# A change to a kernel

A Trainium2 kernel in Tile for eight cores. Each change is traced through the code before it is run; then its result is given, and at the end why.

## The inputs

From the reference program:

~~~python
D_MODEL = 1024
BATCH = 1
SEQ = 256
DEPTH = 2
HEAD_DIM = 64
D_MIX = D_MODEL
N_HEADS_TOTAL = D_MIX // HEAD_DIM
N_HEADS_DIL = N_HEADS_TOTAL // 2
N_LRU_BLOCKS = N_HEADS_TOTAL // 4
N_HEADS_SB = N_HEADS_TOTAL // 4
W_DIL = N_HEADS_DIL * HEAD_DIM
W_LRU = N_LRU_BLOCKS * HEAD_DIM
W_SB = N_HEADS_SB * HEAD_DIM
D_IN = 4 * W_DIL + 2 * W_LRU + 4 * W_SB
ROPE_DIM = HEAD_DIM // 4
ROPE_THETA = 500000.0
DILATED_PATTERNS = ((128, 1), (512, 4), (2048, 16))
CONV_WIDTH = 4
LRU_C = 8.0
Q_BLOCK = 128
EPS = 1e-6
kernel_name = 'hybrid_dilated_rglru_stickbreaking'
_drawn_inputs = setup_float32
def setup_float32(seed: int = 0) -> dict:
    key = jax.random.key(0)
    ks = jax.random.split(key, 13)
    f32 = jnp.float32
    x = jax.random.normal(ks[0], (BATCH, SEQ, D_MODEL), f32)
    norm_gain = 1.0 + 0.02 * jax.random.normal(ks[1], (DEPTH, D_MODEL), f32)
    w_in = jax.random.normal(ks[2], (DEPTH, D_MODEL, D_IN), f32) * D_MODEL ** -0.5
    conv_w = jax.random.normal(ks[3], (DEPTH, CONV_WIDTH, W_LRU), f32) * CONV_WIDTH ** -0.5
    conv_b = 0.01 * jax.random.normal(ks[4], (DEPTH, W_LRU), f32)
    gate_a_w = jax.random.normal(ks[5], (DEPTH, N_LRU_BLOCKS, HEAD_DIM, HEAD_DIM), f32) * HEAD_DIM ** -0.5
    gate_a_b = 0.01 * jax.random.normal(ks[6], (DEPTH, N_LRU_BLOCKS, HEAD_DIM), f32)
    gate_x_w = jax.random.normal(ks[7], (DEPTH, N_LRU_BLOCKS, HEAD_DIM, HEAD_DIM), f32) * HEAD_DIM ** -0.5
    gate_x_b = 0.01 * jax.random.normal(ks[8], (DEPTH, N_LRU_BLOCKS, HEAD_DIM), f32)
    u = jax.random.uniform(ks[9], (DEPTH, W_LRU), f32, minval=0.9, maxval=0.999)
    a0 = u ** (1.0 / LRU_C)
    lru_lambda = jnp.log(a0) - jnp.log1p(-a0)
    w_out = jax.random.normal(ks[10], (DEPTH, D_MIX, D_MODEL), f32) * D_MIX ** -0.5
    final_gain = 1.0 + 0.02 * jax.random.normal(ks[11], (D_MODEL,), f32)
    return {'x': x, 'norm_gain': norm_gain, 'w_in': w_in, 'conv_w': conv_w, 'conv_b': conv_b,
            'gate_a_w': gate_a_w, 'gate_a_b': gate_a_b, 'gate_x_w': gate_x_w, 'gate_x_b': gate_x_b,
            'lru_lambda': lru_lambda, 'w_out': w_out, 'final_gain': final_gain}
def setup_float32(seed=0):
    import zlib
    import numpy as np
    out = dict(_drawn_inputs(seed))
    spreads = {}
    factors = {'norm_gain': 4.688,
     'conv_b': 3.54,
     'gate_a_b': 29.979,
     'gate_x_b': 26.581,
     'final_gain': 8.008}
    for name, (base, spread) in spreads.items():
        noise = np.random.default_rng([zlib.crc32(name.encode()), seed]).standard_normal(out[name].shape)
        drawn = base * np.exp(spread * noise) if base else spread * noise
        out[name] = __import__('jax').numpy.asarray(drawn.astype(out[name].dtype))
    for name, factor in factors.items():
        out[name] = (out[name] * factor).astype(out[name].dtype)
    return out
def setup_inputs():
    return {k: jnp.asarray(v).astype(jnp.bfloat16) for k, v in setup_float32(0).items()}
~~~

## The kernel

This version passes the check below.

~~~python
import numpy as np
import ml_dtypes
from concourse import mybir
import concourse.bass as bass
from concourse.libnrt import PhysicalAddress
from concourse.replica_groups import get_dma_mask_from_physical, logical_to_physical_core_id
BF = mybir.dt.bfloat16
F32 = mybir.dt.float32
HF = mybir.dt.float16
AF = mybir.ActivationFunctionType
ALU = mybir.AluOpType
AX = mybir.AxisListType
ET = mybir.EngineType
NEG = -30000.0
EPS = 1e-6
LOW = -43.0
A0, B0, L0, G0, V0, NC = 0, 128, 256, 384, 512, 608
CORES = ("core_a", "core_b", "hbm")
PAIR = ("core_a", "core_b")
GROUPS = [list(range(8))]
def input_shard_spec():
    return {
        "w_out": (None, None, CORES),
        "conv_w": (None, None, PAIR),
        "conv_b": (None, PAIR),
        "gate_a_w": (None, PAIR, None, "hbm"),
        "gate_a_b": (None, PAIR, "hbm"),
        "gate_x_w": (None, PAIR, None, "hbm"),
        "gate_x_b": (None, PAIR, "hbm"),
        "lru_lambda": (None, CORES),
        "final_gain": (CORES,),
    }
def _tables():
    bf = ml_dtypes.bfloat16
    q = np.arange(128)[:, None]
    k = np.arange(128)[None, :]
    def logc(delta):
        c = ((delta >= 0) & (delta <= 128)).astype(np.float64)
        c += (delta >= 0) & (delta % 4 == 0)
        c += (delta >= 0) & (delta % 16 == 0)
        v = np.where(c > 0, np.log(np.maximum(c, 1)), NEG)
        return v
    cb = np.stack([logc(q - k), logc(128 + q - k), logc(q - k)], axis=1).astype(np.float16)
    pos = np.arange(256, dtype=np.float64)
    inv = 500000.0 ** (-np.arange(0, 16, 2, dtype=np.float64) / 16)
    ang = inv[:, None] * pos[None, :]
    s = 8.0 ** -0.5
    c16 = np.concatenate([np.cos(ang), np.cos(ang)], 0) * s
    s16 = np.concatenate([-np.sin(ang), np.sin(ang)], 0) * s
    rope = np.concatenate([c16, s16, 0 * s16, s16], 0).astype(np.float32)
    sel = np.zeros((8, 64, 32))
    for r in range(8):
        for j in range(32):
            sel[r, (r % 2) * 32 + j, j] = 1.0
    return cb, rope, sel.astype(bf)
def flat(ap):
    return ap.rearrange("p a b -> p (a b)")
def kernel(tc, ins, outs):
    nc = tc.nc
    out = outs[0]
    x_d, w_d, wo_d = ins["x"], ins["w_in"], ins["w_out"]
    cb_np, rope_np, sel_np = _tables()
    cb_d = nc.inline_tensor(cb_np, name="cb")
    rope_d = nc.inline_tensor(rope_np, name="rope")
    sel_d = nc.inline_tensor(sel_np, name="sel")
    V, S, P, T = nc.vector, nc.scalar, nc.gpsimd, nc.tensor
    with tc.sbuf_pool(name="sb", bufs=1) as sb, tc.psum_pool(name="ps", bufs=1) as ps, \
            nc.allow_non_contiguous_dma(reason="small parameter loads"), \
            tc.manual_schedule(engines={ET.PE, ET.Activation, ET.DVE, ET.SP, ET.Pool}):
        def tl(shape, dt, name):
            return sb.tile(shape, dt, name=name)
        def pt(shape, tag, dt=F32):
            return ps.tile(shape, dt, tag=tag, name=tag)
        xn = tl([128, 2, 1024], BF, "xn")
        ng = tl([8, 128], BF, "ng")
        gw = tl([64, 2, 96], BF, "gw")
        gbt = tl([128, 2], BF, "gbt")
        bcol = tl([128, 2], F32, "bcol")
        bx = tl([64, 2], F32, "bx")
        gwd = tl([64, 2, 3, 2, 32], BF, "gwd")
        cw = tl([64, 2, 4], BF, "cw")
        cvb = tl([64, 2], BF, "cvb")
        lam = tl([64, 2], BF, "lam")
        S.preload_act_table_set("natural_log_exp_and_others")
        for c, eng in ((0, nc.sync), (512, nc.sync)):
            eng.dma_start(out=xn[:, :, c:c + 512], in_=x_d[0].rearrange("(t p) d -> p t d", p=128)[:, :, c:c + 512])
        nc.scalar.dma_start(out=ng[:], in_=ins["norm_gain"][0, :].rearrange("(k p) -> k p", p=128))
        nc.scalar.dma_start(out=cvb[:], in_=ins["conv_b"][:, :].rearrange("l c -> c l"))
        pid = nc.sync.partition_id()
        pair = pid >> 1
        w = [tl([128, 8, NC], BF, f"w{l}") for l in range(2)]
        wo = [tl([128, 8, 128], BF, f"wo{l}") for l in range(2)]
        def wload(l, c0, n, src):
            nc.sync.dma_start(
                out=w[l][:, :, c0:c0 + n],
                in_=w_d[l].rearrange("(k p) e -> p k e", p=128)[:, :, bass.ds(src, n)])
        def wload_qk(l):
            wload(l, A0, 64, pid * 64)
            wload(l, B0, 64, pid * 64 + 512)
        def wload_gates(l):
            wload(l, G0, 64, pid * 64 + 1536)
            wload(l, G0 + 64, 32, pid * 32 + 2304)
            wload(l, G0 + 96, 32, pid * 32 + 3328)
        def wload_v(l):
            wload(l, V0 + 64, 32, pid * 32 + 3072)
            wload(l, V0, 64, pid * 64 + 1024)
        def wload_x(l):
            wload(l, L0, 64, pair * 64 + 2048)
        def wload_qs(l):
            wload(l, A0 + 64, 64, pair * 64 + 2560)
        def wload_ks(l):
            wload(l, B0 + 64, 64, pair * 64 + 2816)
        def woload(l):
            nc.sync.dma_start(out=wo[l][0:64, :, :], in_=wo_d[l, 0:512, :].rearrange("(r p) e -> p r e", p=64))
            nc.sync.dma_start(out=wo[l][64:96, :, :], in_=wo_d[l, 512:768, :].rearrange("(r p) e -> p r e", p=32))
            nc.sync.dma_start(out=wo[l][96:128, :, :], in_=wo_d[l, 768:1024, :].rearrange("(r p) e -> p r e", p=32))
        xs_nat = tl([128, 2, 128], BF, "xs_nat")
        hgb = tl([128, 1], BF, "hgb")
        wload_qk(0)
        nc.sync.dma_start(out=gw[:, 0, 64:96], in_=sel_d[bass.ds(pid, 1), :, :].rearrange("a i o -> i (a o)"))
        wload_x(0)
        wload_qs(0)
        wload_ks(0)
        wload_gates(0)
        wload_v(0)
        nc.sync.dma_start(out=xs_nat[:], in_=x_d[0].rearrange("(t p) d -> p t d", p=128)[:, :, bass.ds(pid * 128, 128)])
        nc.sync.dma_start(out=hgb[:], in_=ins["norm_gain"][1, bass.ds(pid * 128, 128)].rearrange("(p a) -> p a", a=1))
        woload(0)
        wload_x(1)
        wload_qk(1)
        wload_qs(1)
        wload_gates(1)
        cwf = tl([64, 2, 4], F32, "cwf")
        xl = [tl([64, 259], HF, f"xl{l}") for l in range(2)]
        wc = [tl([64, 4, 96], BF, f"wc{l}") for l in range(2)]
        def prep_conv(l, eng):
            for j in range(4):
                eng.tensor_scalar(wc[l][:, j, :], gw[:, l, :], cwf[:, l, j:j + 1], None, ALU.mult)
        def prep_rot(l, c):
            dst = L0 + (64 if c == A0 else 96)
            P.tensor_copy(w[l][:, :, dst:dst + 8], w[l][:, :, c + 8:c + 16])
            P.tensor_copy(w[l][:, :, dst + 8:dst + 16], w[l][:, :, c:c + 8])
        zer = tl([128, 256], HF, "zer")
        V.memset(zer[:], 0.0)
        for l in range(2):
            V.memset(w[l][:, :, L0 + 80:L0 + 96], 0.0)
            V.memset(w[l][:, :, L0 + 112:L0 + 128], 0.0)
        gen = tl([128, 8, 128], HF, "gen")
        V.memset(gen[:, 0, :], 0.0)
        for l in range(2):
            V.memset(xl[l][:, 0:3], 0.0)
        P.affine_select(out=gen[:, 0, :], in_=gen[:, 0, :], pattern=[[-1, 128]], base=0, channel_multiplier=1, compare_op=ALU.not_equal, fill=1.0)
        rope = tl([128, 2, 256], F32, "rope")
        V.memset(rope[:, 0, :], 8.0 ** -0.5)
        V.memset(rope[:, 1, :], 0.0)
        P.dma_start(out=gw[:, :, 0:32], in_=ins["gate_a_w"][:, 0, :, :].rearrange("l i o -> i l o"))
        P.dma_start(out=gw[:, :, 32:64], in_=ins["gate_x_w"][:, 0, :, :].rearrange("l i o -> i l o"))
        P.dma_start(out=cw[:], in_=ins["conv_w"][:, :, :].rearrange("l w c -> c l w"))
        P.dma_start(out=gbt[0:32, :], in_=ins["gate_a_b"][:, 0, :].rearrange("l c -> c l"))
        P.dma_start(out=gbt[64:96, :], in_=ins["gate_x_b"][:, 0, :].rearrange("l c -> c l"))
        P.dma_start(out=rope[0:16, 0, :], in_=rope_d[0:16, :])
        P.dma_start(out=rope[64:112, 1, :], in_=rope_d[16:64, :])
        prep_rot(0, A0)
        P.dma_start(out=lam[0:32, :], in_=ins["lru_lambda"][:, :].rearrange("l c -> c l"))
        prep_rot(0, B0)
        cb = tl([128, 3, 128], HF, "cbt")
        P.dma_start(out=cb[:], in_=cb_d[:, :, :])
        P.tensor_copy(cwf[:], cw[:])
        V.memset(gen[:, 1:4, :], 0.0)
        for i in (1, 3):
            P.affine_select(out=gen[:, i, :], in_=gen[:, i, :], pattern=[[1, 128]], base=0, channel_multiplier=-1, compare_op=ALU.is_gt, fill=NEG)
        V.memset(gen[:, 4, :], -1.0)
        P.affine_select(out=gen[:, 4, :], in_=gen[:, 4, :], pattern=[[-1, 128]], base=0, channel_multiplier=1, compare_op=ALU.is_ge, fill=0.0)
        V.memset(gen[:, 5, :], -1.0)
        V.memset(gen[:, 6:8, :], 0.0)
        shc = flat(gen[:, 6:8, :])
        P.affine_select(out=shc, in_=shc, pattern=[[-1, 256]], base=1, channel_multiplier=1, compare_op=ALU.not_equal, fill=1.0)
        ident, zmask, tri, mones = gen[:, 0, :], gen[:, 1:4, :], gen[:, 4, :], gen[:, 5, :]
        fg = tl([128, 128], BF, "fg")
        P.dma_start(out=fg[:], in_=ins["final_gain"][:].partition_broadcast(128))
        onesr = tl([128, 128], HF, "onesr")
        V.memset(onesr[:], 1.0)
        onec = tl([128, 1], BF, "onec")
        V.memset(onec[:], 1.0 / 1024)
        epst = tl([128, 1], F32, "epst")
        V.memset(epst[:], EPS)
        hight = tl([128, 1], F32, "hight")
        V.memset(hight[:], -LOW)
        dmy = pt([128, 256], "D")
        def dummy(n):
            for _ in range(n):
                T.matmul(dmy[:], zer[:, 0:128], zer[:], start=True, stop=True)
        dummy(18)
        hgain = tl([128, 1], F32, "hgain")
        lamf = tl([64, 2], F32, "lamf")
        le = tl([64, 2], F32, "le")
        lsl = tl([64, 2], F32, "lsl")
        ss = tl([128, 2, 2], F32, "ss")
        junk = tl([128, 512], BF, "junk")
        junk2 = tl([128, 512], BF, "junk2")
        for i in range(2):
            c = slice(i * 512, i * 512 + 512)
            S.activation(junk[:], xn[:, 0, c], AF.Square, accum_out=ss[:, i, 0:1])
            V.scalar_tensor_tensor(junk2[:], xn[:, 1, c], 1.0, xn[:, 1, c], ALU.mult, ALU.mult, accum_out=ss[:, i, 1:2])
        V.tensor_tensor(ss[:, 0, :], ss[:, 0, :], ss[:, 1, :], ALU.add)
        rs = tl([128, 2], F32, "rs")
        dr = tl([128, 2, 128], HF, "dr")
        S.activation(rs[:], ss[:, 0, :], AF.Ln, scale=1.0 / 1024, bias=epst[:])
        S.activation(rs[:], rs[:], AF.Exp, scale=-0.5)
        ngp = pt([128, 8], "m")
        ngT = tl([128, 8], F32, "ngT")
        T.matmul(ngp[:], ng[:], gen[0:8, 0, 0:8], start=True, stop=True)
        V.tensor_copy(ngT[:], ngp[:])
        for t in range(2):
            V.tensor_scalar(dr[:, t, :], ident, rs[:, t:t + 1], None, ALU.mult)
        dummy(2)
        hT = tl([128, 8, 256], HF, "hT")
        def trans(k):
            tp = pt([128, 256], ("tp1", "Z", "B", "A", "m", "G")[k % 6])
            for t in range(2):
                T.matmul(tp[:, t * 128:(t + 1) * 128], xn[:, t, k * 128:(k + 1) * 128], dr[:, t, :], start=(t == 0), stop=(t == 1))
            if k % 2 == 0:
                V.tensor_scalar(hT[:, k, :], tp[:], ngT[:, k:k + 1], None, ALU.mult)
            else:
                S.mul(hT[:, k, :], tp[:], ngT[:, k:k + 1])
        bps = []
        def prep_bias_pe(l):
            if l == 0:
                V.tensor_copy(gbt[32:64, :], gbt[0:32, :])
                V.tensor_copy(gbt[96:128, :], gbt[64:96, :])
            V.tensor_copy(gwd[:, l], gw[:, l, :].rearrange("p (g c) -> p g c", g=3).unsqueeze(2).to_broadcast([64, 3, 2, 32]))
            g = gwd[:, l].rearrange("p g a c -> p (g a c)")
            bp = pt([128, 2], "G")
            bps.append(bp)
            T.matmul(bp[:, 0:1], g[:, 0:128], cvb[:, l:l + 1], start=True, stop=True)
            T.matmul(bp[0:64, 1:2], g[:, 128:192], cvb[:, l:l + 1], start=True, stop=True)
        def prep_bias_add(l):
            bp = bps[l]
            V.tensor_tensor(bcol[:, l:l + 1], bp[:, 0:1], gbt[:, l:l + 1], ALU.add)
            V.tensor_copy(bx[:, l:l + 1], bp[0:64, 1:2])
        yall = [tl([128, 8, 256], HF, f"yall{l}") for l in range(2)]
        hall = tl([128, 2, 8, 128], BF, "hall")
        hg = tl([128, 256], BF, "hg")
        sqo = tl([128, 256], BF, "sqo")
        ssp = tl([128, 2], F32, "ssp")
        ssall = tl([128, 8, 2], F32, "ssall")
        finall = [tl([128, 8, 64], F32, f"finall{t}") for t in range(2)]
        fssall = [tl([128, 8, 1], F32, f"fssall{t}") for t in range(2)]
        hown = tl([128, 256], BF, "hown")
        for l in range(2):
            W = w[l]
            Y = yall[l]
            sends = tc.collective(replica_groups=GROUPS, shared_outs=[Y[:]], sems=3)
            ycc = sends.__enter__()
            def hk(k, t=None):
                if l == 0:
                    return hT[:, k, :] if t is None else hT[:, k, t * 128:(t + 1) * 128]
                return hall[:, :, k, :] if t is None else hall[:, t, k, :]
            def projT(tag, c0):
                p = pt([128, 256], tag)
                for k in range(8):
                    T.matmul(p[:], W[:, k, c0:c0 + 128], hk(k), start=(k == 0), stop=(k == 7))
                return p
            def half(p, c0, t):
                for k in range(8):
                    T.matmul(p[:, t * 128:(t + 1) * 128], W[:, k, c0:c0 + 128], hk(k, t), start=(k == 0 and t == 0), stop=(k == 7 and t == 1))
            gs = tl([128, 256], F32, f"gs{l}")
            eg = tl([128, 256], F32, f"eg{l}")
            sg = tl([128, 256], F32, f"sg{l}")
            eri = tl([128, 128], F32, f"eri{l}")
            qT = tl([128, 256], HF, f"qT{l}")
            kT = tl([128, 256], HF, f"kT{l}")
            tqk = tl([32, 2, 256], HF, f"tqk{l}")
            Cr, Sr, rbc, rtok = rope[:, 0, :], rope[:, 1, :], None, None
            if l == 0:
                pL = pt([128, 256], "L")
                def mmL(k):
                    T.matmul(pL[:], W[:, k, L0:L0 + 128], hk(k), start=(k == 0), stop=(k == 7))
                for k in range(8):
                    trans(k)
                    if k >= 6:
                        mmL(k - 6)
                for k in range(2, 8):
                    mmL(k)
                prep_conv(0, V)
                S.copy(xl[l][:, 3:259], pL[0:64, :])
                pA = projT("A", A0)
                pB = projT("B", B0)
                prep_bias_pe(0)
                V.tensor_tensor(qT[:], pA[:], Cr, ALU.mult)
                V.tensor_tensor(tqk[:, 0, :], pL[64:96, :], Sr[64:96, :], ALU.mult)
                V.tensor_tensor(tqk[:, 1, :], pL[96:128, :], Sr[96:128, :], ALU.mult)
                V.tensor_copy(lamf[0:32, :], lam[0:32, :])
                V.tensor_copy(lamf[32:64, :], lam[0:32, :])
                S.activation(le[:], lamf[:], AF.Abs)
                S.activation(le[:], le[:], AF.Exp, scale=-1.0)
                S.activation(le[:], le[:], AF.Ln, bias=1.0)
            else:
                pL = pt([128, 256], "L")
                pA = pt([128, 256], "A")
                half(pL, L0, 0)
                half(pA, A0, 0)
                ssr = tl([128, 2], F32, "ssr")
                V.tensor_reduce(ssr[:], ssall[:].rearrange("p r t -> p t r"), AX.X, ALU.add)
                rtok = tl([128, 2], HF, "rtok")
                S.activation(ssr[:], ssr[:], AF.Ln, bias=epst[:])
                S.activation(rtok[:], ssr[:], AF.Exp, scale=-0.5)
                rp = pt([128, 256], "Z")
                for t in range(2):
                    T.matmul(rp[:, t * 128:(t + 1) * 128], rtok[:, t:t + 1].to_broadcast([128, 128]), ident, start=(t == 0), stop=(t == 1))
                rbc = tl([128, 256], F32, "rbc")
                S.copy(rbc[:], rp[:])
                crt = tl([128, 2, 256], F32, "crt")
                half(pL, L0, 1)
                half(pA, A0, 1)
                P.tensor_tensor(crt[:, 0, :], rope[:, 0, :], rbc[:], ALU.mult)
                V.tensor_tensor(crt[64:128, 1, :], rope[64:128, 1, :], rbc[64:128, :], ALU.mult)
                V.tensor_tensor(xl[l][:, 3:259], pL[0:64, :], rbc[0:64, :], ALU.mult)
                Cr, Sr = crt[:, 0, :], crt[:, 1, :]
            def conv(tag, n, c0):
                p = pt([n, 128], tag)
                for j in range(4):
                    for b in range(n // 32):
                        hf, c = b % 2, c0 + 32 * (b // 2)
                        T.matmul(p[32 * b:32 * b + 32, :], wc[l][:, j, c:c + 32], xl[l][:, j + 128 * hf:j + 128 * hf + 128],
                                 start=(j == 0), stop=(j == 3))
                return p
            def gate_clamp():
                V.tensor_scalar(eri[:], pg[:], bcol[:, l:l + 1], LOW, ALU.add, ALU.max)
            if l == 1:
                pB = projT("B", B0)
                V.tensor_tensor(qT[:], pA[:], Cr, ALU.mult)
                V.tensor_tensor(tqk[:, 0, :], pL[64:96, :], Sr[64:96, :], ALU.mult)
                V.tensor_tensor(tqk[:, 1, :], pL[96:128, :], Sr[96:128, :], ALU.mult)
            pg = conv("m", 128, 0)
            P.tensor_tensor(qT[0:32, :], qT[0:32, :], tqk[:, 0, :], ALU.add)
            V.tensor_tensor(kT[:], pB[:], Cr, ALU.mult)
            if l == 0:
                prep_bias_add(0)
            gate_clamp()
            S.activation(eri[:], eri[:], AF.Exp, scale=-1.0)
            S.activation(eri[:], eri[:], AF.Ln, bias=1.0)
            la = tl([64, 3, 128], F32, f"la{l}")
            a, ix, m = (la[:, i, :] for i in range(3))
            hs = tl([128, 256], F32, f"hs{l}")
            hl = hs[64:96, :]
            if l == 1:
                V.tensor_tensor(kT[0:32, :], kT[0:32, :], tqk[:, 1, :], ALU.add)
                pW = pt([128, 3, 128], "L")
                T.matmul(flat(pW[:]), ident, flat(zmask), start=True, stop=False)
            pZ = pt([128, 3, 128], "Z")
            T.matmul(flat(pZ[:, 0:2, :]), kT[64:128, 0:128], qT[64:128, :], start=True, stop=False)
            T.matmul(pZ[:, 2, :], kT[64:128, 128:256], qT[64:128, 128:256], start=False, stop=True)
            pG = projT("G", G0)
            ez = tl([128, 3, 128], F32, f"ez{l}")
            V.scalar_tensor_tensor(ez[:], pZ[:], -LOW, zmask, ALU.min, ALU.add)
            S.activation(ez[:], ez[:], AF.Exp)
            S.activation(eri[:], eri[:], AF.Exp, scale=-1.0)
            if l == 0:
                V.tensor_tensor(kT[0:32, :], kT[0:32, :], tqk[:, 1, :], ALU.add)
                V.tensor_scalar(lamf[:], lamf[:], 0.0, 8.0, ALU.min, ALU.mult)
                V.scalar_tensor_tensor(lsl[:], le[:], -8.0, lamf[:], ALU.mult, ALU.add)
            S.activation(a, eri[0:64, :], AF.Exp, scale=lsl[:, l:l + 1])
            sp = tl([128, 3, 128], HF, f"sp{l}")
            S.activation(sp[:], ez[:], AF.Ln, bias=1.0)
            pS = pt([128, 3, 128], "A")
            T.matmul(flat(pS[:]), ident, flat(cb[:]), start=True, stop=False)
            T.matmul(pS[:, 0, :], qT[0:64, 0:128], kT[0:64, 0:128], start=False, stop=False)
            T.matmul(flat(pS[:, 1:3, :]), qT[0:64, 128:256], kT[0:64, :], start=False, stop=True)
            px = conv("m", 64, 64)
            if l == 0:
                pW = pt([128, 3, 128], "L")
                T.matmul(flat(pW[:]), ident, flat(zmask), start=True, stop=False)
            pv = pt([128, 2, 96], "tp1")
            for t in range(2):
                for k in range(8):
                    T.matmul(pv[:, t, :], hk(k, t), W[:, k, V0:V0 + 96], start=(k == 0), stop=(k == 7))
            T.matmul(flat(pW[:]), tri, flat(sp[:]), start=False, stop=False)
            T.matmul(pW[:, 1, :], mones, sp[:, 2, :], start=False, stop=True)
            if l == 0:
                gs = pG
            else:
                V.tensor_tensor(gs[:], pG[:], rbc[:], ALU.mult)
            V.tensor_scalar(eg[:], gs[:], LOW, None, ALU.max)
            V.tensor_tensor(m, a, a, ALU.mult)
            nm = tl([128, 2], F32, f"nm{l}")
            V.tensor_reduce(nm[:, 0:1], pS[:, 0, :], AX.X, ALU.max, negate=True)
            V.tensor_reduce(nm[:, 1:2], flat(pS[:, 1:3, :]), AX.X, ALU.max, negate=True)
            V.scalar_tensor_tensor(ix, px[:], bx[:, l:l + 1], eri[64:128, :], ALU.add, ALU.mult)
            pe = tl([128, 3, 128], HF, f"pe{l}")
            sm = tl([128, 2], F32, f"sm{l}")
            S.activation(m, m, AF.Ln, scale=-0.9999999, bias=1.0)
            S.activation(eg[:], eg[:], AF.Exp, scale=-1.0)
            S.activation(m, m, AF.Exp, scale=0.5)
            S.activation(pe[:, 0, :], pS[:, 0, :], AF.Exp, bias=nm[:, 0:1], accum_out=sm[:, 0:1])
            S.activation(eg[:], eg[:], AF.Ln, bias=1.0)
            S.activation(flat(pe[:, 1:3, :]), flat(pS[:, 1:3, :]), AF.Exp, bias=nm[:, 1:2], accum_out=sm[:, 1:2])
            V.tensor_tensor(ix, ix, m, ALU.mult)
            v = tl([128, 2, 96], HF, f"v{l}")
            if l == 0:
                V.tensor_copy(v[:], pv[:])
            else:
                V.tensor_tensor(v[:], pv[:], rtok[:].unsqueeze(2).to_broadcast([128, 2, 96]), ALU.mult)
            S.activation(eg[:], eg[:], AF.Exp, scale=-1.0)
            stick = tl([128, 3, 128], HF, f"stick{l}")
            S.activation(stick[:], pW[:], AF.Exp)
            V.tensor_tensor_scan(hl[:, 0:128], a[0:32], ix[0:32], 0.0, ALU.mult, ALU.add)
            pd = pt([128, 2, 32], "tp1")
            T.matmul(pd[:, 0, :], shc[:, 0:128], v[:, 0, 64:96], start=True, stop=False)
            T.matmul(pd[:, 1, :], shc[:, 128:256], v[:, 0, 64:96], start=False, stop=False)
            T.matmul(pd[:, 1, :], shc[:, 0:128], v[:, 1, 64:96], start=False, stop=True)
            rsm = tl([128, 2], F32, f"rsm{l}")
            V.reciprocal(rsm[:], sm[:])
            V.tensor_tensor_scan(hl[:, 128:256], a[32:64], ix[32:64], hl[:, 127:128], ALU.mult, ALU.add)
            dg = tl([128, 2, 128], HF, f"dg{l}")
            for t in range(2):
                V.tensor_scalar(dg[:, t, :], ident, rsm[:, t:t + 1], None, ALU.mult)
            dv = tl([128, 2, 32], HF, f"dv{l}")
            V.tensor_tensor(dv[:], pd[:], v[:, :, 64:96], ALU.subtract)
            dummy(3)
            pPT = pt([128, 3, 128], "B")
            pT = tl([128, 3, 128], HF, f"pT{l}")
            for b in range(3):
                T.matmul(pPT[:, b, :], pe[:, b, :], dg[:, (b + 1) // 2, :], start=True, stop=True)
            S.copy(pT[:], pPT[:])
            pys = pt([32, 256], "Z")
            T.matmul(pys[:], v[:, 0, 64:96], shc, start=True, stop=False)
            T.matmul(pys[:, 128:256], v[:, 1, 64:96], shc[:, 0:128], start=False, stop=False)
            T.matmul(pys[:], dv[:, 0, :], flat(stick[:, 0:2, :]), start=False, stop=False)
            T.matmul(pys[:, 128:256], dv[:, 1, :], stick[:, 2, :], start=False, stop=True)
            py = pt([64, 256], "B")
            T.matmul(py[:], v[:, 0, 0:64], flat(pT[:, 0:2, :]), start=True, stop=False)
            T.matmul(py[:, 128:256], v[:, 1, 0:64], pT[:, 2, :], start=False, stop=True)
            dummy(13 if l == 0 else 9)
            y = tl([128, 256], HF, f"y{l}")
            V.tensor_tensor(sg[:], gs[:], eg[:], ALU.mult)
            V.tensor_tensor(y[64:96, :], hl, sg[64:96, :], ALU.mult)
            V.tensor_tensor(y[96:128, :], pys[:], sg[96:128, :], ALU.mult)
            V.tensor_tensor(y[0:64, :], py[:], sg[0:64, :], ALU.mult)
            if l == 0:
                for t in range(2):
                    P.memset(finall[t][:], 0.0)
                    P.memset(fssall[t][:], 0.0)
                P.tensor_copy(gw[:, 1, 64:96], gw[:, 0, 64:96])
                prep_conv(1, P)
                prep_rot(1, A0)
                prep_rot(1, B0)
            pieces, groups = ((64, 96), (96, 128), (0, 64)), ((0, 128),)
            incs = [ycc.remote_dma_broadcast_einops(Y[p0:p1], y[p0:p1, :], remote_sem=ycc.sems[i], repeat="R p f -> S p R f")
                    for i, (p0, p1) in enumerate(pieces)]
            for i, (p0, p1) in enumerate(pieces):
                ycc.wait_inc(ycc.sems[i], incs[i], acquire=[Y[p0:p1]])
            sends.__exit__(None, None, None)
            if l == 0:
                V.memset(w[1][:, 0, B0 + 64:B0 + 65], 0.0)
                V.memset(w[1][:, 0, V0:V0 + 1], 0.0)
                V.memset(w[1][:, 0, V0 + 64:V0 + 65], 0.0)
                wload_ks(1)
                wload_v(1)
                prep_bias_pe(1)
                prep_bias_add(1)
                V.tensor_copy(hgain[:], hgb[:])
                sends = tc.collective(replica_groups=GROUPS, shared_outs=[hall[:], ssall[:]], sems=3)
                hcc = sends.__enter__()
                po = [pt([128, 128], "AL"[t]) for t in range(2)]
                pss = pt([128, 2], "B")
                for t in range(2):
                    T.matmul(po[t][:], xs_nat[:, t, :], ident, start=True, stop=False)
                for t in range(2):
                    for r in range(8):
                        T.matmul(po[t][:], wo[0][:, r, :], Y[:, r, t * 128:(t + 1) * 128], start=False, stop=(r == 7))
                for t in range(2):
                    c = slice(t * 128, t * 128 + 128)
                    S.mul(hg[:, c], po[t][:], hgain[:])
                    S.activation(sqo[:, c], po[t][:], AF.Square)
                    T.matmul(pss[:, t:t + 1], sqo[:, c], onec[:], start=(t == 0), stop=(t == 1))
                for t in range(2):
                    V.tensor_copy(hown[:, t * 128:(t + 1) * 128], po[t][:])
                V.tensor_copy(ssp[:], pss[:])
                dummy(5)
                inc0 = hcc.remote_dma_broadcast_einops(hall[:, 0], hg[:, 0:128], remote_sem=hcc.sems[0], repeat="R p f -> S p R f")
                inc1 = hcc.remote_dma_broadcast_einops(ssall[:], ssp[:], remote_sem=hcc.sems[1], repeat="R p f -> S p R f")
                inc2 = hcc.remote_dma_broadcast_einops(hall[:, 1], hg[:, 128:256], remote_sem=hcc.sems[2], repeat="R p f -> S p R f")
                hcc.wait_inc(hcc.sems[0], inc0, acquire=[hall[:, 0]])
                hcc.wait_inc(hcc.sems[1], inc1, acquire=[ssall[:]])
                hcc.wait_inc(hcc.sems[2], inc2, acquire=[hall[:, 1]])
                sends.__exit__(None, None, None)
                V.memset(wo[1][:, 0, 0:1], 0.0)
                woload(1)
            else:
                fin = [tl([128, 64], F32, f"fin{t}") for t in range(2)]
                fss = [tl([128, 1], F32, f"fss{t}") for t in range(2)]
                sends = tc.collective(replica_groups=GROUPS, shared_outs=[finall[0][:], finall[1][:], fssall[0][:], fssall[1][:]], sems=4)
                fcc = sends.__enter__()
                po = [pt([128, 128], "AG"[t]) for t in range(2)]
                for t in range(2):
                    T.matmul(po[t][:], hown[:, t * 128:(t + 1) * 128], ident, start=True, stop=False)
                for i, (p0, p1) in enumerate(groups):
                    for t in range(2):
                        for r in range(8):
                            T.matmul(po[t][:], Y[p0:p1, r, t * 128:(t + 1) * 128], wo[1][p0:p1, r, :], start=False, stop=(r == 7))
                for t in range(2):
                    S.activation(junk[:, 0:128], po[t][:], AF.Square, accum_out=fss[t][:])
                    V.tensor_tensor(fin[t][:].bitcast(BF), po[t][:], fg[:], ALU.mult)
                for arm in tc.SwitchCoreId([ET.Pool], n=512):
                    rank = arm.logical % 8
                    cores = [logical_to_physical_core_id(arm.logical - rank + r, arm.node_id_4) for r in range(8)]
                    masks = [get_dma_mask_from_physical(c, cores[0]) for c in cores]
                    root = PhysicalAddress.from_phys(cores[0], node_id=arm.pa.node_id)
                    parts = ((fssall[0], fss[0]), (finall[0], fin[0]), (fssall[1], fss[1]), (finall[1], fin[1]))
                    for i, (dst, src) in enumerate(parts):
                        fcc.remote_dma(dst[:, rank, :], src[:], remote_sem=fcc.sems[i], pid=root.pnc, routing_id=root.rid,
                                       dma_engine_mask=masks[rank])
                    if rank == 0:
                        for i, (dst, src) in enumerate(parts):
                            fcc.wait_inc(fcc.sems[i], sum(m.bit_count() for m in masks), acquire=[dst[:]])
                sends.__exit__(None, None, None)
                fr = tl([128, 2], F32, "fr")
                ot = tl([128, 2, 1024], BF, "ot")
                for t in range(2):
                    V.tensor_reduce(fr[:, t:t + 1], fssall[t][:, :, 0], AX.X, ALU.add)
                    S.activation(fr[:, t:t + 1], fr[:, t:t + 1], AF.Ln, scale=1.0 / 1024, bias=epst[:])
                    S.activation(fr[:, t:t + 1], fr[:, t:t + 1], AF.Exp, scale=-0.5)
                for t, c, n, eng in ((0, 0, 2, nc.sync), (0, 2, 6, nc.scalar), (1, 0, 8, nc.sync)):
                    V.tensor_scalar(ot[:, t, c * 128:(c + n) * 128].rearrange("p (r c) -> p r c", r=n), finall[t][:, c:c + n, :].bitcast(BF), fr[:, t:t + 1], None, ALU.mult)
                    eng.dma_start(out=out[0, t * 128:(t + 1) * 128, c * 128:(c + n) * 128], in_=ot[:, t, c * 128:(c + n) * 128])
~~~

## The check

Each version is built for the chip and then run in the instruction-level simulator with its race detector on. The run must end, and the outputs must be finite and agree with the reference within bounds. A version can fail by a data race, a semaphore race, a deadlock, NaN or inf, wrong values, a read of memory that it has not written, or a refusal by the build. The simulator fills memory that was never written with NaN and refuses most reads of bytes that still belong to an earlier tile. Tile gives a tile its slot at its first write; tiles of one tag take their slots in the order in which the code first writes them, while other ready work may be reordered; a deadlock over slots is found when the kernel is built. The race detector takes semaphore waits and drains, with what follows from them, as order. Queue order serves between TensorE's matmuls and transposes, except in the row-tile case below; on another engine it does not order a compute instruction's write after an earlier compute instruction's read, whatever the distance. It also counts as data races, when nothing orders them, two engines on one PSUM bank and 32-partition quadrant, reads included; two matmuls from different row tiles of one tiling mode into one bank and quadrant; and two Pool instructions in which different Q7 cores both read or both write the same 16 partitions, the cores being counted from each operand's start partition. A wait on an engine's compute instruction covers its earlier compute instructions. Most reads of SBUF or PSUM bytes last written under another tensor's name are refused, padding included.

## Change 1, to the kernel above

~~~diff
--- before.py
+++ after.py
@@ -280,11 +280,13 @@
                     trans(k)
                     if k >= 6:
                         mmL(k - 6)
-                for k in range(2, 8):
-                    mmL(k)
+                pA = pt([128, 256], "D")
+                def mmA(k):
+                    T.matmul(pA[:], W[:, k, A0:A0 + 128], hk(k), start=(k == 0), stop=(k == 7))
+                for f, k in ((mmL, 2), (mmL, 3), (mmL, 4), (mmA, 0), (mmA, 1), (mmA, 2), (mmA, 3), (mmL, 5), (mmA, 4), (mmL, 6), (mmA, 5), (mmL, 7), (mmA, 6), (mmA, 7)):
+                    f(k)
                 prep_conv(0, V)
                 S.copy(xl[l][:, 3:259], pL[0:64, :])
-                pA = projT("A", A0)
                 pB = projT("B", B0)
                 prep_bias_pe(0)
                 V.tensor_tensor(qT[:], pA[:], Cr, ALU.mult)
@@ -521,6 +523,6 @@
                     V.tensor_reduce(fr[:, t:t + 1], fssall[t][:, :, 0], AX.X, ALU.add)
                     S.activation(fr[:, t:t + 1], fr[:, t:t + 1], AF.Ln, scale=1.0 / 1024, bias=epst[:])
                     S.activation(fr[:, t:t + 1], fr[:, t:t + 1], AF.Exp, scale=-0.5)
-                for t, c, n, eng in ((0, 0, 2, nc.sync), (0, 2, 6, nc.scalar), (1, 0, 8, nc.sync)):
+                for t, c, n, eng in ((0, 0, 4, nc.sync), (0, 4, 4, nc.scalar), (1, 0, 8, nc.sync)):
                     V.tensor_scalar(ot[:, t, c * 128:(c + n) * 128].rearrange("p (r c) -> p r c", r=n), finall[t][:, c:c + n, :].bitcast(BF), fr[:, t:t + 1], None, ALU.mult)
                     eng.dma_start(out=out[0, t * 128:(t + 1) * 128, c * 128:(c + n) * 128], in_=ot[:, t, c * 128:(c + n) * 128])
~~~

### Trace

1. Hunk 1 (layer 0 of the projections): the plain loop `mmL(2..7)` and `pA = projT("A", A0)` go. In their place, `pA = pt([128, 256], "D")` takes PSUM tag D, `mmA(k)` writes it, and a 14-entry list interleaves `mmL` and `mmA`. Hunk 2 (the output loop): the pieces of token tile 0 change from 2 and 6 groups of 128 columns to 4 and 4. It touches `ot`, `finall[0]` and `out`.

2. The list in hunk 1. `trans(k)` runs for k = 0..7, and `mmL(0)`, `mmL(1)` run at k = 6, 7. The list then gives mmL 2, 3, 4, 5, 6, 7 and mmA 0, 1, 2, 3, 4, 5, 6, 7, each in order and each once. `mmL(7)` carries stop, `mmA(0)` start, `mmA(7)` stop. Two accumulation groups are open at once: would the start of `mmA(0)` clear the bits of pL? The Trainium skill's page on PSUM says a first matmul clears only the 2 KiB bank of its own output. Tag L and tag D are different slots, each padded to a bank, so the partial sum of pL survives. All `hT[:, k, :]` are written by the eight `trans` calls that precede the list.

3. Operands of `mmA`: `W[:, k, A0:A0+128]` is columns 0 to 127, loaded by `wload_qk(0)` and `wload_qs(0)` as before; `hk(k)` is `hT[:, k, :]`, 256 columns of fp16. Output is 256 fp32, 1024 bytes, within a bank. The reader `V.tensor_tensor(qT[:], pA[:], Cr, ALU.mult)` takes one PSUM input and one SBUF input. Shapes and legality hold.

4. PSUM space: tags are D, m, tp1, Z, B, A, G, L, eight tags with `bufs=1`, eight banks of 2 KiB. No tag is added, so the space is unchanged; tag D gets a second tile in its single slot.

5. Who holds the slot of D? `dmy = pt([128, 256], "D")` is created once, and `dummy(18)` writes it first, ahead of everything here; `dummy(2)` follows before `trans`. So `dmy` owns the slot when `mmA(0)` wants its first write. Question: is `dmy` finished by then? The function is `T.matmul(dmy[:], zer[:, 0:128], zer[:], start=True, stop=True)` and names that same tile object on every call; nothing creates another one.

6. Later calls: in the layer body `dummy(3)` runs before `pPT`, `dummy(13 if l == 0 else 9)` after `py`, and `dummy(5)` after `V.tensor_copy(ssp[:], pss[:])` at l = 0; at l = 1 there are 3 and 9 more. These 33 matmuls write `dmy` after pA in the code. The tile's release depends on all of its accessors, so the slot of D comes free only after the last `dummy(9)` of layer 1.

7. Does anything let those later calls go before `mmA(0)`? They are on TensorE, and `manual_schedule` includes `ET.PE`, so the code's order is the queue's order: `mmA(0)` is ahead of `dummy(3)`. Data holds only the real work behind pA: `qT` needs pA, pS needs `qT`, and Y needs the results that follow; the dummy matmuls read only `zer`, so it is the queue's order that holds them. `mmA(0)` waits for the release of `dmy`; that release waits for matmuls queued behind `mmA(0)`. The cycle has no exit.

8. Compare the reuse of other tags for a similar shape. The `trans` tile of tag A (k = 3) has its last reader in `S.mul` of that call, so it ends before the pA of the old code; bp of tag G is read last by `prep_bias_add(0)`, ahead of `projT("G", G0)`. In these, all accesses of the older tile precede the first write of the newer. Tag D is different, since `dmy` lives through the kernel.

9. With pA gone from tag A, layer 0's pS follows the `trans` tile of k = 3 there; that tile is long read. This place holds.

10. Hunk 2: piece (0, 0, 4) gives columns 0 to 511 and groups 0 to 3; (0, 4, 4) gives 512 to 1023 and groups 4 to 7; (1, 0, 8) gives all of tile 1. The rearranged output is [128, 4, 128] and `finall[t][:, c:c+4, :].bitcast(BF)` is [128, 4, 128]. Every column is written once and each DMA reads what its own piece wrote.

11. Weighing: the interleave, the bits and the output split hold. The slot of D is asked for by pA while `dmy` still has later accesses queued behind it, on every schedule. The forecast is a deadlock over slots, found by the build before any value is computed.

Verdict before the run: it deadlocks (chance of passing: 3 in 100).

### Result

The version deadlocked.

~~~text
concourse.bass_interp.DeadlockException: Deadlock detected!
Tile D_309 (needed by I-313, InstMatmult from kernel.py::285) is waiting for a slot of tag 'D' (without tag= or offset=, a tile's tag is its name) of pool 'ps' (bufs=1); all of that tag's slots are held by D_208.
If the tiles on a line above must be live at the same time, raise bufs= for their tag or give some of them another tag.
Core 0, ins I-314, InstMatmult from kernel.py::285 deadlocked waiting for instruction I-313, InstMatmult from kernel.py::285 to start in instruction I-314
Core 0, ins I-315, InstMatmult from kernel.py::285 deadlocked waiting for instruction I-314, InstMatmult from kernel.py::285 to start in instruction I-315
Core 0, ins I-317, InstMatmult from kernel.py::278 deadlocked waiting for instruction I-316, InstMatmult from kernel.py::285 to start in instruction I-317
Core 0, ins I-318, InstMatmult from kernel.py::285 deadlocked waiting for instruction I-317, InstMatmult from kernel.py::278 to start in instruction I-318
Core 0, ins I-319, InstMatmult from kernel.py::278 deadlocked waiting for instruction I-317, InstMatmult from kernel.py::278 to start in instruction I-319
Core 0, ins I-319, InstMatmult from kernel.py::278 deadlocked waiting for instruction I-318, InstMatmult from kernel.py::285 to start in instruction I-319
Core 0, ins I-320, InstMatmult from kernel.py::285 deadlocked waiting for instruction I-319, InstMatmult from kernel.py::278 to start in instruction I-320
Core 0, ins I-320, InstMatmult from kernel.py::285 deadlocked waiting for instruction I-318, InstMatmult from kernels/tile_own_c
~~~

## Trying a fix

Steps 5 to 7 found it: D_309 is pA, D_208 is `dmy`, I-313 is `mmA(0)`; the message is cut at its end. pA needs a bank apart from pL whose earlier tile has ended; tag A, its former place, supplies that and leaves the list intact.

~~~diff
--- before.py
+++ after.py
@@ -281,5 +281,5 @@
                     if k >= 6:
                         mmL(k - 6)
-                pA = pt([128, 256], "D")
+                pA = pt([128, 256], "A")
                 def mmA(k):
                     T.matmul(pA[:], W[:, k, A0:A0 + 128], hk(k), start=(k == 0), stop=(k == 7))
~~~

`mmA(0)` then waits only for the `S.mul` of `trans(3)`, which stands ahead of it and needs nothing behind it. Tag L stays another bank, so the two open groups keep their bits. pS takes tag A after the `qT` multiply has read pA, as in the passing kernel. The eight banks are unchanged, and `dmy` is alone in D again. The earlier need for the A0 columns and the 4 and 4 output split show no hidden fault. Chance of passing: 95 in 100.

The patched version passed the check.

The pass confirms that the interleave builds and gives right values with pA in tag A; the patched version was not run on a chip. The patch cures the fault and gives up only the place in tag D. "waits only for the `S.mul`" is true of the slot alone: `mmA(0)` also needs its columns of `W` and `hT[:, 0, :]`. The output split passed too, but no run tested it alone.

## Why change 1 failed

The rule is that a tile gives up its slot only after all its accessors, and a queue kept in code order cannot bring later accessors ahead of a matmul that waits for that slot. It comes from how tiles are released in Tile and from `ET.PE` in `manual_schedule`. Before the change `dmy` was the only tile of tag D, so its long life held up no other tile.

On a chip. The build stops while the instructions are being ordered, so no program exists and nothing reaches a chip.

On a chip. The build stops while the instructions are being ordered, so no program exists and nothing reaches a chip.

The trace in hindsight. Steps 5 to 7 decided it, and they hold.

The count of step 6 is right: 3 + 13 + 5 matmuls in layer 0 and 3 + 9 in layer 1 make 33. Step 2 gives the order within each accumulation group, and that holds.

The patched version keeps the interleave and the 4 and 4 output split and passes with both. Its two open groups are in tags L and A, again two banks, so the argument of step 2 carries over from tag D.

To carry over. When a new tile is given a tag with a single slot, in PSUM or in SBUF, look for every later access of the tile that already holds that slot, warm-up matmuls included. If such an access must come after the new tile's first write, because a queue is kept in code order or because it needs data that the new tile leads to, the slot never comes free.
